# A change to a kernel

A Trainium2 kernel in raw Bass. Each change is traced through the code before it is run; then its result is given, and at the end why.

## The inputs

From the reference program:

~~~python
D_MODEL = 1024
BATCH = 1
SEQ = 1024
DEPTH = 1
DEC_BATCH = 8
DEC_SEQ = 8
PAST_LEN = 2048
PAGE_SIZE = 128
MIX_WIDTH = D_MODEL
DA_WIDTH = MIX_WIDTH // 2
DA_HEAD_DIM = 64
DA_HEADS = DA_WIDTH // (2 * DA_HEAD_DIM)
HG_WIDTH = MIX_WIDTH - DA_WIDTH
HG_EXPAND = 128
HG_HEADS = HG_WIDTH // HG_EXPAND
HG_DV = HG_WIDTH // HG_HEADS
HG_CHUNK = 64
Q_BLOCK = 128
N_GROUPS = 4
EXPERTS_PER_GROUP = 4
N_EXPERTS = N_GROUPS * EXPERTS_PER_GROUP
TOP_K_INNER = 2
EXPERT_FF = D_MODEL // 4
IN_COLS = 3 * DA_WIDTH + 4 * HG_WIDTH
EPS = 1e-6
NEG_INF = -1e30
kernel_name = "hymba_diffattn_hgrn2_hiermoe_step"
~~~

The reference program's inputs, by name, type and shape:

~~~text
x_prompt: float32 [1, 1024, 1024]
x_sample: float32 [8, 8, 1024]
cache_k: float32 [1, 160, 128, 4, 128]
cache_v: float32 [1, 160, 128, 4, 128]
state_hgrn: float32 [1, 8, 4, 128, 128]
page_table: int32 [8, 16]
norm1_w: float32 [1, 1024]
w_in: float32 [1, 1024, 3584]
q_norm_w: float32 [1, 64]
k_norm_w: float32 [1, 64]
lambda_q1: float32 [1, 64]
lambda_k1: float32 [1, 64]
lambda_q2: float32 [1, 64]
lambda_k2: float32 [1, 64]
subln_w: float32 [1, 128]
hg_lb: float32 [2, 512]
hg_norm_w: float32 [1, 128]
w_out: float32 [1, 1024, 1024]
norm2_w: float32 [1, 1024]
w_router_grp: float32 [1, 1024, 4]
b_router_grp: float32 [1, 4]
w_router_exp: float32 [1, 1024, 16]
b_router_exp: float32 [1, 16]
w_gate: float32 [1, 16, 1024, 256]
w_up: float32 [1, 16, 1024, 256]
w_down: float32 [1, 16, 256, 1024]
~~~

## The kernel

This version passes the check below. Parts that the changes do not touch are left out, as marked.

~~~python
from contextlib import ExitStack
import concourse.bass as bass
from concourse import mybir
F32 = mybir.dt.float32
F32R = mybir.dt.float32r
I32 = mybir.dt.int32
U8 = mybir.dt.uint8
ALU = mybir.AluOpType
ACT = mybir.ActivationFunctionType
AX = mybir.AxisListType
D = 1024
KD = D // 128
SEQ = 1024
NT = SEQ // 128
DB, DS = 8, 8
NS = DB * DS
TOK = SEQ + NS
TILES = NT + 1
GROUPS = [(0, 384), (384, 384), (768, 320)]
HEADS = 4
PAGE = 128
PAGES = 16
PG = 4
NPG = PAGES // PG
NE, NG, EG = 16, 4, 4
# ... lines 26 to 38 left out
class Steps:
    def __init__(self, eng, sem):
        self.eng, self.sem, self.n, self.turn, self.per = eng, sem, 0, 0, 0
    def __call__(self, ins):
        ins.then_inc(self.sem, 1)
        self.n += 1
    def wait(self):
        self.eng.wait_ge(self.sem, self.turn * self.per + self.n)
    def begin(self, turn, per):
        self.turn, self.per, self.start = turn, per, self.n
    def end(self, turns):
        assert self.n - self.start == self.per, (self.n - self.start, self.per)
        self.n = self.start + turns * self.per
        self.turn, self.per = 0, 0
# ... lines 53 to 59 left out
        sb = lambda n, s, dt=F32: ctx.enter_context(nc.sbuf_tensor(n, s, dt))
        m.ident = sb("ident", [128, 128])
# ... lines 62 to 75 left out
        m.qbd = sb("qbd", [128, HEADS, DB, 32])
        m.kS = sb("kS", [128, HEADS, NS])
# ... lines 78 to 82 left out
        m.ps = ctx.enter_context(nc.psum_tensor("ps", [128, 8, 512], F32))
# ... lines 84 to 105 left out
def scope(nc, ctx):
    sb = lambda n, s, dt=F32: ctx.enter_context(nc.sbuf_tensor(n, s, dt))
    made = []
    def sem(n):
        made.append(ctx.enter_context(nc.semaphore(n)))
        return made[-1]
    sem.made = made
# ... lines 113 to 118 left out
def norm_phase(nc, a, m):
    with ExitStack() as ctx:
        sb, sem = scope(nc, ctx)
# ... lines 122 to 136 left out
        act_step = sem("n_act_step")
        dve_step = sem("n_dve_step")
# ... lines 139 to 187 left out
        def _(sp):
            def load(t, u, free):
                if free is not None:
                    sp.wait_ge(xs_ready, free)
                n = 128 if not isinstance(t, int) or t < NT else NS
                src = xp[t, :, :] if n == 128 else a.x_sample.rearrange("b t d -> (b t) d")
                sp.dma_start(xb[0:n, u, :], src).then_inc(x_in[u], 16)
# ... lines 195 to 289 left out
def proj_phase(nc, a, out, m):
# ... lines 291 to 294 left out
    with ExitStack() as ctx:
        sb, sem = scope(nc, ctx)
# ... lines 297 to 309 left out
        gate, sp_gate = sem("p_gate"), sem("p_sp_gate")
# ... lines 311 to 406 left out
def attention_phase(nc, a, out, m):
# ... lines 408 to 410 left out
    with ExitStack() as ctx:
        sb, sem = scope(nc, ctx)
# ... lines 413 to 415 left out
        P = sb("a_P", [128, 2, SEQ])
# ... lines 417 to 421 left out
        nmx = sb("a_nmx", [128, 2])
# ... lines 423 to 431 left out
        v_in = sem("a_v_in")
# ... lines 433 to 438 left out
        kt_done, kt_ready = sem("a_kt_done"), sem("a_kt_ready")
        stored = sem("a_stored")
        saved = sem("a_saved")
        scored, max_ready, exp_done = sem("a_scored"), sem("a_max_ready"), sem("a_exp_done")
        a_ready, at_done, at_ready, av_done = sem("a_a_ready"), sem("a_at_done"), sem("a_at_ready"), sem("a_av_done")
        o_squared, o_meaned, o_read, ro_ready = (sem(n) for n in ("a_o_squared", "a_o_meaned", "a_o_read", "a_ro_ready"))
        head_done = sem("a_head_done")
        dve_step = sem("a_dve_step")
        old_sems, m.old_sems = m.old_sems, sem.made
        block = ctx.enter_context(nc.Block())
        flat = m.ps[:, :, :].rearrange("p b n -> p (b n)")
# ... lines 450 to 493 left out
        def _(pe):
# ... lines 495 to 504 left out
            def head(h, prepare_next):
# ... lines 506 to 509 left out
                last.then_inc(kt_done, 1)
                pe.wait_ge(kt_ready, h + 1)
# ... lines 512 to 523 left out
                def score(i):
                    L = (i + 1) * 128
                    for mm in range(2):
                        if i:
                            pe.wait_ge(exp_done, h * 16 + 2 * i - 1 + mm)
                        for c in range(0, L, 512):
                            w0 = min(512, L - c)
                            last = pe.matmul(m.ps[:, 2 * mm + c // 512, 0:w0],
                                             qT[64 * mm:64 * mm + 64, i * 128:i * 128 + 128],
                                             kT[64 * mm:64 * mm + 64, c:c + w0], start=True, stop=True)
                        last.then_inc(scored, 1)
                score(0)
                for i in range(NT):
# ... lines 537 to 549 left out
                    if i == 0:
                        pe.wait_ge(v_in, h * 16 + 16)
# ... lines 552 to 554 left out
                    last.then_inc(av_done, 1)
# ... lines 556 to 567 left out
        def _(act):
# ... lines 569 to 576 left out
            def norms(h):
                for n, (rr, banks) in enumerate(((rq, (0, 1, 2)), (rk, (3, 4, 5)))):
# ... lines 579 to 583 left out
                    act.activation(rr[:, :], rr[:, :], ACT.Exp, scale=-0.5).then_inc(r_ready[n], 1)
            def head(h, last):
                def round_w(n):
                    act.wait_ge(w_in, h * NZ * 16 + n * 16 + 16)
                    act.activation(wh[:, n % 2, :, :], w[:, :, :], ACT.Copy).then_inc(w_rounded, 1)
                def read_unit(q):
# ... lines 590 to 593 left out
                    act.activation(zs[:, c0:c0 + w0], m.ps[:, 7, 0:w0], ACT.Copy).then_inc(z_read, 1)
                def read_o(g):
                    act.wait_ge(av_done, h * NT + 4 * g + 4)
# ... lines 597 to 599 left out
                def exps(i):
                    L = (i + 1) * 128
                    for mm in range(2):
                        act.wait_ge(max_ready, h * 16 + 2 * i + mm + 1)
                        act.activation(P[:, mm, 0:L], flat[:, 1024 * mm:1024 * mm + L], ACT.Exp,
                                       bias=nmx[:, mm:mm + 1], accum_out=l[:, mm:mm + 1]).then_inc(exp_done, 1)
                exps(0)
                for i in range(NT):
                    act.wait_ge(at_done, h * NT + i + 1 + 1)
                    L = (i + 1) * 128
                    act.activation(AT[:, 0:L], flat[:, 2048:2048 + L], ACT.Copy).then_inc(at_ready, 1)
# ... lines 611 to 631 left out
                act.activation(ro[:, :], ro[:, :], ACT.Exp, scale=-0.5).then_inc(ro_ready, 1)
# ... lines 633 to 638 left out
        def _(dve):
# ... lines 640 to 649 left out
            def head(h, prepare_next):
                dve.wait_ge(stored, h * 32 + 1)
                dve.wait_ge(kt_done, h + 1)
                for g in range(2):
                    step(dve.tensor_copy(kt[:, 4 * g:4 * g + 4, :], m.ps[:, 3 + g, :].rearrange("p (t e) -> p t e", t=4)))
                dve.tensor_copy(kt[0:NS, NT, :], m.ps[0:NS, 5, 0:128]).then_inc(kt_ready, 1)
                def maxes(i):
                    L = (i + 1) * 128
                    for mm in range(2):
                        dve.wait_ge(scored, h * 16 + 2 * i + mm + 1)
                        d = flat[:, 1024 * mm + L - 128:1024 * mm + L]
                        step(dve.tensor_tensor(d, d, m.causal[:, :], ALU.add))
                        step.wait()
                        dve.tensor_reduce(nmx[:, mm:mm + 1], flat[:, 1024 * mm:1024 * mm + L], AX.X, ALU.max,
                                          negate=True).then_inc(max_ready, 1)
# ... lines 665 to 669 left out
                for i in range(NT):
                    L = (i + 1) * 128
                    dve.wait_ge(exp_done, h * 16 + 2 * i + 2)
                    step(dve.reciprocal(r[:, :], l[:, :]))
                    step.wait()
                    step(dve.tensor_tensor(r[:, :], r[:, :], m.coef[:, :], ALU.mult))
                    step.wait()
                    dve.wait_ge(at_done, h * NT + i + 1)
                    step(dve.tensor_scalar(A[:, 0:L], P[:, 0, 0:L], r[:, 0:1], None, ALU.mult))
                    step.wait()
                    dve.scalar_tensor_tensor(A[:, 0:L], P[:, 1, 0:L], r[:, 1:2], A[:, 0:L],
                                             ALU.mult, ALU.add).then_inc(a_ready, 1)
# ... lines 682 to 695 left out
def hgrn_phase(nc, a, out, m):
    RL = 4
# ... lines 698 to 701 left out
    with ExitStack() as ctx:
        sb, sem = scope(nc, ctx)
# ... lines 704 to 715 left out
        X = sb("h_X", [128, RL, TOK])
# ... lines 717 to 720 left out
        S = sb("h_S", [128, NT + 1, 128])
# ... lines 722 to 725 left out
        v_in = sem("h_v_in")
# ... lines 727 to 730 left out
        sub_done, exp_done, x_ready, level_done, level_read = (sem(f"h_{n}") for n in (
# ... lines 732 to 739 left out
        gate, gate_pool = sem("h_gate"), sem("h_gate_pool")
        iota_done, setup_step, dve_step = sem("h_iota_done"), sem("h_setup_step"), sem("h_dve_step")
        old_sems, m.old_sems = m.old_sems, sem.made
        block = ctx.enter_context(nc.Block())
        flat = m.ps[:, :, :].rearrange("p b n -> p (b n)")
        def heads(eng, prepare, head, steps=None, per=0):
# ... lines 746 to 762 left out
        def _(sp):
# ... lines 764 to 772 left out
            def head(h, load_next_z):
                sp.wait_ge(o_done, h + 1)
                sp.sem_inc(sp_gate, 1)
                sp.dma_start(v[:, 0:NT, :], zi[h, :, :, :]).then_inc(v_in, 16)
                sp.dma_start(v[0:NS, NT, :], m.zi[h, SEQ:TOK, :]).then_inc(v_in, 16)
# ... lines 778 to 785 left out
        def _(pool):
            for s in old_sems:
                pool.sem_clear(s)
            pool.iota(si[:, :], [[0, 128]], base=0, channel_multiplier=1).then_inc(iota_done, 1)
            pool.iota(ti[:, :], [[1, 128]], base=0, channel_multiplier=0).then_inc(iota_done, 1)
            pool.memset(S[:, 0, :], 0.0).then_inc(iota_done, 1)
            pool.memset(keep[:, :], 1.0).then_inc(iota_done, 1)
            pool.wait_ge(iota_done, 4)
            pool.memset(keep[:, 0:SEQ].rearrange("p (n c) -> p n c", c=128)[:, :, 0:1], 0.0).then_inc(iota_done, 1)
            pool.memset(keep[:, SEQ:TOK].rearrange("p (n c) -> p n c", c=DS)[:, :, 0:1], 0.0).then_inc(iota_done, 1)
            def head(h, _):
# ... lines 797 to 802 left out
                for lv in range(LEVELS):
                    u = lv % RL
                    pool.wait_ge(exp_done, h * LEVELS + lv + 1)
# ... lines 806 to 819 left out
        def _(pe):
            pe.sem_inc(o_done, 1)
            with pe.Fori(0, HEADS) as h:
# ... lines 823 to 829 left out
                pe.wait_ge(v_in, h * 32 + 32)
# ... lines 831 to 862 left out
                for n in range(DB):
                    pe.matmul(m.ps[:, 2, n * DS:n * DS + DS], Ss[:, n, :], qe[:, SEQ + n * DS:SEQ + n * DS + DS],
# ... lines 865 to 869 left out
                for o, s0, n0 in ((3 * 512, 0, 512), (6 * 512, 512, 512), (7 * 512, 1024, NS)):
                    last = pe.matmul(flat[:, o:o + n0], m.ones[:, :], so[:, s0:s0 + n0], start=True, stop=True)
                last.then_inc(o_meaned, 1)
        @block.scalar
        def _(act):
# ... lines 875 to 877 left out
            def open_gates(h):
                if not (isinstance(h, int) and h == 0):
# ... lines 880 to 887 left out
            def decays(h):
                act.wait_ge(b_ready, h + 1)
                bp = b[:, 0:SEQ].rearrange("p (n c) -> p n c", c=128)[:, :, 127:128]
                bs = b[:, SEQ:TOK].rearrange("p (n c) -> p n c", c=DS)[:, :, DS - 1:DS]
                act.activation(eB[:, 0:NT].unsqueeze(2), bp, ACT.Exp)
                act.activation(eB[:, NT:NT + DB].unsqueeze(2), bs, ACT.Exp)
                act.activation(eb[:, :], b[:, :], ACT.Exp).then_inc(eb_ready, 1)
                act.wait_ge(kd_sub, h + 1)
                act.activation(kd[:, :], kd[:, :], ACT.Exp).then_inc(kd_exp, 1)
            def head(h, last):
                for lv in range(LEVELS):
                    wd = TOK if lv < SAMPLE_LEVELS else SEQ
                    act.wait_ge(sub_done, h * LEVELS + lv + 1)
                    act.activation(E[:, lv % RL, 0:wd], E[:, lv % RL, 0:wd], ACT.Exp).then_inc(exp_done, 1)
# ... lines 902 to 905 left out
                for bk, s0, n0 in OG:
                    act.activation(oT[:, s0:s0 + n0], m.ps[:, bk, 0:n0], ACT.Copy)
# ... lines 908 to 912 left out
                for bk, (_, s0, n0) in zip((3, 6, 7), OG):
                    ins = act.activation(ro[:, s0:s0 + n0], m.ps[:, bk, 0:n0], ACT.Ln, bias=m.eps[:, :])
                ins.then_inc(o_read, 1)
                act.wait_ge(o_read, h + 1 + 1)
                act.activation(ro[:, :], ro[:, :], ACT.Exp, scale=-0.5).then_inc(ro_ready, 1)
            open_gates(0)
            decays(0)
            with act.Fori(0, HEADS - 1) as h:
# ... lines 921 to 923 left out
        def _(dve):
            step = Steps(dve, dve_step)
# ... lines 926 to 935 left out
            def prepare(h):
                dve.wait_ge(sig["f"], h + 1 + 1)
                step(dve.tensor_scalar(f[:, :], f[:, :], m.lb1[:, bass.ds(h, 1)], m.lb[:, bass.ds(h, 1)], ALU.mult, ALU.add))
                step.wait()
                dve.sem_inc(f_ready, 1)
                step(dve.tensor_scalar(kk[:, :], f[:, :], -1.0, 1.0, ALU.mult, ALU.add))
# ... lines 942 to 944 left out
                if isinstance(h, int):
                    dve.wait_ge(iota_done, 6)
                dve.tensor_tensor_scan(b[:, :], keep[:, :], lf[:, :], 0.0, ALU.mult, ALU.add).then_inc(b_ready, 1)
                dve.wait_ge(b_ready, h + 1)
                for c0, c1, c in ((0, SEQ, 128), (SEQ, TOK, DS)):
# ... lines 950 to 957 left out
            def head(h, prepare_next):
                def collect(lv):
                    dve.wait_ge(level_done, h * NL + lv + 1)
                    if lv:
                        dve.wait_ge(level_read, h * NL + lv)
                    dve.sem_inc(gate, 1)
                    u = lv % 2
                    mk = mask[:, lv, :].unsqueeze(1).to_broadcast([128, 4, 128])
                    for g2 in range(2):
                        last = dve.copy_predicated(AT[:, 4 * g2:4 * g2 + 4, :], mk,
                                                   m.ps[:, 2 * u + g2, :].rearrange("p (t n) -> p t n", t=4))
                    if lv in SL:
                        last = dve.copy_predicated(AT[0:NS, NT, 0:NS], mask[0:NS, lv, 0:NS], m.ps[0:NS, 4 + u, 0:NS])
                    last.then_inc(level_read, 1)
                dve.wait_ge(v_in, h * 32 + 32)
# ... lines 973 to 979 left out
                collect(0)
# ... lines 981 to 984 left out
                for t in range(NT):
                    ins = dve.scalar_tensor_tensor(S[:, t + 1, :], S[:, t, :], eB[:, t:t + 1],
                                                   flat[:, 3072 + t * 128:3200 + t * 128], ALU.mult, ALU.add)
                    step(ins)
                    step.wait()
                dve.sem_inc(s_ready, 1)
                for lv in range(1, NL):
                    collect(lv)
# ... lines 993 to 996 left out
                for n in range(DB):
                    step(dve.scalar_tensor_tensor(Sn[:, n, :], Ss[:, n, :], eB[:, NT + n:NT + n + 1],
                                                  flat[:, 2048 + n * 128:2176 + n * 128], ALU.mult, ALU.add))
                step.wait()
# ... lines 1001 to 1007 left out
            def masks():
                setup = Steps(dve, setup_step)
                setup(dve.tensor_tensor(xi[:, :], si[:, :], ti[:, :], ALU.bitwise_xor))
                setup(dve.tensor_tensor(gt[:, :], ti[:, :], si[:, :], ALU.is_gt))
                setup(dve.tensor_tensor(mask[:, LEVELS, :], ti[:, :], si[:, :], ALU.is_equal))
                setup.wait()
                setup(dve.tensor_scalar(sh[:, :], si[:, :], 3, None, ALU.logical_shift_right))
                setup.wait()
                setup(dve.tensor_tensor(bmask[:, :], sh[0:NS, 0:DB], ti[0:NS, 0:DB], ALU.is_equal))
                setup.wait()
                for lv in range(LEVELS):
                    setup(dve.tensor_scalar(sh[:, :], xi[:, :], lv, None, ALU.logical_shift_right))
                    setup.wait()
                    setup(dve.scalar_tensor_tensor(mask[:, lv, :], sh[:, :], 1, gt[:, :], ALU.is_equal, ALU.mult))
                    setup.wait()
            def prepare_first(h):
                prepare(h)
                if isinstance(h, int):
                    masks()
# ... lines 1027 to 1046 stand in the diff
        C = sb("d_C", [128, 2, 32])
        cmask = sb("d_cmask", [128, DS])
        pr = sb("d_pr", [128, 1], I32)
        tq = sb("d_tq", [128, 1], I32)
        tk = sb("d_tk", [128, DS], I32)
        tqf = sb("d_tqf", [128, 1])
        mx = sb("d_mx", [128, 2])
        nmx = sb("d_nmx", [128, 1])
        l = sb("d_l", [128, 2])
        r = sb("d_r", [128, 1])
# ... lines 1057 to 1125 stand in the diff
            pool.memset(pat1[:, :], 0.0).then_inc(iota_done, 1)
            pool.iota(pr[:, :], [[0, 1]], base=0, channel_multiplier=1).then_inc(iota_done, 1)
            pool.iota(tk[:, :], [[1, DS]], base=0, channel_multiplier=0).then_inc(iota_done, 1)
            pool.wait_ge(iota_done, 4)
            for p, base in ((pat0, 0), (pat1, -DS)):
                v = p[:, :].rearrange("p (h t) -> p h t", h=HEADS)
                pool.affine_select(out=v, in_=v, compare_op=ALU.not_equal, fill=1.0, base=base,
# ... lines 1133 to 1255 stand in the diff
            act.activation(ro[:, :, :], mean, ACT.Ln, bias=m.eps[:, :]).then_inc(o_read, 1)
            act.wait_ge(o_read, 1)
            act.activation(ro[:, :, :], ro[:, :, :], ACT.Exp, scale=-0.5).then_inc(ro_ready, 1)
# ... lines 1259 to 1264 stand in the diff
            setup.wait()
            setup(dve.tensor_copy(tqf[:, :], tq[:, :]))
# ... lines 1267 to 1340 stand in the diff
def mix_phase(nc, a, m):
    NR = NG + NE
    with ExitStack() as ctx:
        sb, sem = scope(nc, ctx)
        wst = sb("m_wst", [128, 2, D])
        woh, wol = sb("m_woh", [128, KD, D], F32R), sb("m_wol", [128, KD, D], F32R)
        mh, ml = sb("m_mh", [128, 2, KD, 128], F32R), sb("m_ml", [128, 2, KD, 128], F32R)
        xT = sb("m_xT", [128, 2, KD, 128])
        wr = sb("m_wr", [128, KD, NR])
        br = sb("m_br", [128, NR])
        xb = sb("m_xb", [128, 2, D])
        hs = sb("m_hs", [128, 2, D])
        ss = sb("m_ss", [128, 2])
        LG = sb("m_LG", [128, TILES, NR])
        place = sb("m_place", [128, TILES, EG])
        gm, gz, tm, v1, v2, w1, w2 = (sb(f"m_{n}", [128, TILES]) for n in ("gm", "gz", "tm", "v1", "v2", "w1", "w2"))
# ... lines 1357 to 1360 left out
        before = sb("m_before", [128, 128])
# ... lines 1362 to 1376 left out
        gate = sem("m_gate")
# ... lines 1378 to 1381 left out
        act_step, dve_step, pool_step = sem("m_act_step"), sem("m_dve_step"), sem("m_pool_step")
        shifted, exp_done, v_diff, exp2_done = (sem(f"m_{n}") for n in ("shifted", "exp_done", "v_diff", "exp2_done"))
# ... lines 1384 to 1421 left out
        def _(pool):
            step = Steps(pool, pool_step)
            def do(ins):
                step(ins)
                step.wait()
            def split_mix(t):
                u, n = t % 2, rows(t)
                if t >= 2:
                    pool.wait_ge(mixed, 2 * (t - 1))
                    pool.sem_inc(gate, 1)
# ... lines 1432 to 1437 left out
            for e in range(EG):
                do(pool.memset(place[:, :, e:e + 1], float(EG - e)))
# ... lines 1440 to 1454 left out
            for p in (m.pos1, m.pos2):
                for t in range(TILES):
                    n = rows(t)
                    pool.indirect_dma_start(m.slot_rows, bass.IndirectOffsetOnAxis(ap=p[0:n, t:t + 1], axis=0),
# ... lines 1459 to 1462 left out
        def _(pe):
# ... lines 1464 to 1477 left out
            def route(t):
                u, n = t % 2, rows(t)
                pe.wait_ge(hs_ready, t + 1)
                for b in range(2):
                    if t >= 1:
                        pe.wait_ge(evacuated, 2 * (t - 1) + b + 1)
                    for c in range(4):
                        k = 4 * b + c
                        ins = pe.transpose(m.ps[:, 4 + b, c * 128:c * 128 + n], hs[0:n, u, k * 128:k * 128 + 128],
                                           m.ident[0:n, 0:n])
# ... lines 1488 to 1502 left out
            def turn_rows():
                pe.wait_ge(rows_in, 16)
                pe.transpose(m.ps[:, 2, 0:SLOTS], rows_t[:, :], m.ident[0:SLOTS, 0:SLOTS]).then_inc(rows_done, 1)
# ... lines 1506 to 1513 left out
        def _(act):
            load_ln_exp(nc, act)
            for k in range(KD):
                act.wait_ge(wo_in[k % 2], (k // 2 + 1) * 16)
                act.activation(woh[:, k, :], wst[:, k % 2, :], ACT.Copy).then_inc(w_rounded, 1)
            step = Steps(act, act_step)
            for t in range(TILES):
# ... lines 1521 to 1526 left out
                step.wait()
                step(act.activation(ss[0:n, u:u + 1], ss[0:n, u:u + 1], ACT.Ln, scale=1.0 / D, bias=m.eps[0:n, :]))
                step.wait()
                step(act.activation(ss[0:n, u:u + 1], ss[0:n, u:u + 1], ACT.Exp, scale=-0.5))
                step.wait()
                act.activation(hs[0:n, u, :], m.Y[0:n, t, :], ACT.Copy, scale=ss[0:n, u:u + 1]).then_inc(hs_ready, 1)
            act.wait_ge(shifted, 1)
            act.activation(t4[:, :, :], t4[:, :, :], ACT.Exp).then_inc(exp_done, 1)
            act.wait_ge(v_diff, 1)
            act.activation(w2[:, :], w2[:, :], ACT.Exp).then_inc(exp2_done, 1)
        @block.vector
        def _(dve):
            step = Steps(dve, dve_step)
            def add_x(t):
                u, n = t % 2, rows(t)
                dve.wait_ge(x_in[u], (t // 2 + 1) * 16)
                for b in range(2):
                    dve.wait_ge(mixed, 2 * t + b + 1)
                    c = slice(b * 512, b * 512 + 512)
                    dve.tensor_tensor(m.Y[0:n, t, c], m.ps[0:n, 2 * u + b, :], xb[0:n, u, c], ALU.add).then_inc(h_ready, 1)
# ... lines 1547 to 1551 left out
            for t in range(TILES):
# ... lines 1553 to 1563 left out
                dve.tensor_tensor(LG[0:n, t, :], m.ps[0:n, 6 + u, 0:NR], br[0:n, :], ALU.add).then_inc(logits, 1)
            dve.wait_ge(logits, TILES)
            wide = lambda x: x[:, :].unsqueeze(2).to_broadcast([128, TILES, EG])
            def do(ins):
                step(ins)
                step.wait()
# ... lines 1570 to 1579 left out
            dve.wait_ge(exp_done, 1)
# ... lines 1581 to 1631 left out
def moe_phase(nc, a, out, m):
    FC = FF // 128
    EW = KD * 2 * FF
    with ExitStack() as ctx:
        sb, sem = scope(nc, ctx)
# ... lines 1637 to 1665 left out
        def _(sp):
            def load(e, r):
                sp.dma_start(up_w[:, r, :, 0:FF], wg_d[e, :, :, :]).then_inc(w_in[r], 16)
                sp.dma_start(up_w[:, r, :, FF:2 * FF], wu_d[e, :, :, :]).then_inc(w_in[r], 16)
                sp.dma_start(down_w[:, FC * r:FC * r + FC, :], wd_d[e, :, :, :]).then_inc(w_in[r], 16)
# ... lines 1671 to 1688 left out
        def _(pool):
            def gather(i, u, turn):
# ... lines 1691 to 1693 left out
                pool.tensor_copy(idx[:, u:u + 1], m.slot_tok[:, bass.ds(i, 1)]).then_inc(idx_ready, 1)
                pool.wait_ge(idx_ready, i + 1)
                pool.sem_inc(pool_gate, 1)
                pool.indirect_dma_start(xg[:, u, :], None, m.hn_rows,
                                        bass.IndirectOffsetOnAxis(ap=idx[:, u:u + 1], axis=0)).then_inc(x_in[u], 16)
# ... lines 1699 to 1705 left out
            for t in range(TILES):
# ... lines 1707 to 1709 left out
                for j, p in enumerate((m.pos1, m.pos2)):
                    pool.indirect_dma_start(back[0:n, s, j, :], None, m.expert_rows,
                                            bass.IndirectOffsetOnAxis(ap=p[0:n, t:t + 1], axis=0)).then_inc(back_in[s], 16)
# ... lines 1713 to 1790 left out
        def _(act):
# ... lines 1792 to 1794 left out
            def rest(i, u, turn):
                act.wait_ge(h_turned, i + 1)
                act.activation(hT[:, u, :], m.ps[:, 4 + u, 0:FF], ACT.Copy).then_inc(ht_ready, 1)
# ... lines 1798 to 1800 left out
                act.activation(oE[:, u, 0:512], m.ps[:, 6, :], ACT.Copy).then_inc(o_left, 1)
# ... lines 1802 to 1895 left out
~~~

## The check

Each version is built for the chip and then run in the instruction-level simulator with its race detector on. The run must end, and the outputs must be finite and agree with the reference within bounds. A version can fail by a data race, a semaphore race, a deadlock, NaN or inf, wrong values, a read of memory that it has not written, or a refusal by the build. The simulator fills memory that was never written with NaN and refuses most reads of bytes that still belong to an earlier tile.

## Change 1, to the kernel above

~~~diff
--- before.py
+++ after.py
@@ -1027,20 +1027,20 @@
             heads(dve, prepare_first, head, step, 18)
 def decode_phase(nc, a, out, m):
     KEYS = PAGES * PAGE
+    KR = 3
     with ExitStack() as ctx:
         sb, sem = scope(nc, ctx)
         pt = sb("d_pt", [1, DB * PAGES], I32)
-        K = sb("d_K", [128, 2, PG, 512])
+        K = sb("d_K", [128, KR, PG, 512])
         V = sb("d_V", [128, 2, PAGES, 512])
         Vn = sb("d_Vn", [DS, 2, 512])
         sN = sb("d_sN", [128, DS])
-        KT = sb("d_KT", [128, 2, HEADS, PG * PAGE])
-        qb = sb("d_qb", [128, 2, HEADS, 32])
-        kb = sb("d_kb", [128, 2, HEADS, DS])
+        KT = sb("d_KT", [128, 16, PAGES, 32])
+        q4 = sb("d_q4", [128, 4, HEADS, DB, 32])
         P = sb("d_P", [128, 2, KEYS + DS])
         PT = sb("d_PT", [128, 2, PG * 128])
         PTn = sb("d_PTn", [DS, 128])
-        O = sb("d_O", [128, 512])
+        O = sb("d_O", [128, 128])
         pat0 = sb("d_pat0", [128, 32])
         pat1 = sb("d_pat1", [128, 32])
         pat = sb("d_pat", [128, 32])
@@ -1057,69 +1057,58 @@
         oS = sb("d_oS", [128, HEADS, NS])
         so = sb("d_so", [128, HEADS, NS])
         ro = sb("d_ro", [128, HEADS, NS])
-        gate = sem("d_gate")
-        pt_in = sem("d_pt_in")
-        k_in = [sem("d_k_in0"), sem("d_k_in1")]
-        v_in = [sem("d_v_in0"), sem("d_v_in1")]
-        kt_done = sem("d_kt_done")
-        kt_ready = [sem("d_kt_ready_even"), sem("d_kt_ready_odd")]
-        qb_ready, scored, max_ready, exp_done, c_ready = (sem(f"d_{n}") for n in (
-            "qb_ready", "scored", "max_ready", "exp_done", "c_ready"))
+        pt_in, q4_in = sem("d_pt_in"), sem("d_q4_in")
+        k_in = [sem(f"d_k_in{n}") for n in range(KR)]
+        v_in = [sem(f"d_v_in{n}") for n in range(2 * NPG)]
+        vn_in = [sem("d_vn_in0"), sem("d_vn_in1")]
+        kt_ready, scored, new_scores_read = sem("d_kt_ready"), sem("d_scored"), sem("d_new_scores_read")
+        max_ready, exp_done, c_ready = sem("d_max_ready"), sem("d_exp_done"), sem("d_c_ready")
         pt_done, pt_ready, new_done, new_read = (sem(f"d_{n}") for n in ("pt_done", "pt_ready", "new_done", "new_read"))
-        av_done, acc_ready, picked, o_ready = (sem(f"d_{n}") for n in ("av_done", "acc_ready", "picked", "o_ready"))
+        group_done, av_done, acc_ready, picked, o_ready = (sem(f"d_{n}") for n in (
+            "group_done", "av_done", "acc_ready", "picked", "o_ready"))
         o_squared, o_meaned, o_read, ro_ready = (sem(f"d_{n}") for n in ("o_squared", "o_meaned", "o_read", "ro_ready"))
-        iota_done, setup_step, dve_step, act_step = (sem(f"d_{n}") for n in (
-            "iota_done", "setup_step", "dve_step", "act_step"))
+        iota_done, setup_step, dve_step = sem("d_iota_done"), sem("d_setup_step"), sem("d_dve_step")
         block = ctx.enter_context(nc.Block())
         flat = m.ps[:, :, :].rearrange("p b n -> p (b n)")
         kc = a.cache_k[0, :, :, :, :].rearrange("n p h e -> n p (h e)")
         vc = a.cache_v[0, :, :, :, :].rearrange("n p h e -> n p (h e)")
-        S_NEW, PT_NEW, OT = m.ps[:, 4, 0:DS], m.ps[0:DS, 4, 128:256], m.ps[:, 7, 0:HEADS * DS]
-        VROUND = (PAGES + 1) * 16
-        def requests(eng, unit):
-            unit(0, 0, None)
-            with eng.Fori(0, DB // 2 - 1) as i:
-                unit(i * 2 + 1, 1, i)
-                unit(i * 2 + 2, 0, i)
-            unit(DB - 1, 1, DB // 2 - 1)
+        S_NEW, PT_NEW, OT = m.ps[:, 4, 0:DS], m.ps[0:DS, 4, 128:256], m.ps[:, 4, 256:256 + HEADS * DS]
+        ACC = m.ps[:, 7, 0:128]
         @block.sync
         def _(sp):
             sp.dma_start(pt[:, :], a.page_table.rearrange("(o b) n -> o (b n)", o=1)).then_inc(pt_in, 16)
+            for q in range(4):
+                for j in range(4):
+                    sp.dma_start(q4[32 * q:32 * q + 32, j, :, :, :], m.qbd[32 * j:32 * j + 32, :, :, :]).then_inc(q4_in, 16)
             sp.wait_ge(pt_in, 16)
             def page_numbers(b, g):
                 _, pages = nc.values_load_multi_w_load_instructions(
-                    pt[0:1, bass.ds(b * PAGES + g * PG, PG)], engines=[mybir.EngineType.SP], min_val=0,
+                    pt[0:1, b * PAGES + g * PG:b * PAGES + g * PG + PG], engines=[mybir.EngineType.SP], min_val=0,
                     max_val=a.cache_k.shape[1] - 1)
                 return pages
-            def load_keys(b, g, pages, early):
-                if not early or b * NPG + g >= 2:
-                    sp.wait_ge(kt_done, (b * NPG + g - 1) * HEADS)
-                    sp.sem_inc(gate, 1)
+            def load_keys(b, g):
+                n = b * NPG + g
+                pages = page_numbers(b, g)
+                if n >= KR:
+                    sp.wait_ge(kt_ready, n - KR + 1)
                 for j, page in enumerate(pages):
-                    sp.dma_start(K[:, g % 2, j, :], kc[page, :, :]).then_inc(k_in[g % 2], 16)
-            def load_values(u, g, pages):
+                    sp.dma_start(K[:, n % KR, j, :], kc[page, :, :]).then_inc(k_in[n % KR], 16)
+            def load_values(b, g):
+                pages = page_numbers(b, g)
+                if b >= 2:
+                    sp.wait_ge(group_done, (b - 2) * NPG + g + 1)
                 for j, page in enumerate(pages):
-                    sp.dma_start(V[:, u, g * PG + j, :], vc[page, :, :]).then_inc(v_in[u], 16)
-            def load(b, u, early):
-                pages = []
-                for g in range(2):
-                    pages.append(page_numbers(b, g))
-                    load_keys(b, g, pages[g], early)
-                if not early:
+                    sp.dma_start(V[:, b % 2, g * PG + j, :], vc[page, :, :]).then_inc(v_in[b % 2 * NPG + g], 16)
+            for g in range(NPG):
+                load_keys(0, g)
+            for b in range(DB):
+                if b >= 2:
                     sp.wait_ge(av_done, b - 1)
-                    sp.sem_inc(gate, 1)
-                for g in range(2):
-                    load_values(u, g, pages[g])
-                for g in range(2, NPG):
-                    more = page_numbers(b, g)
-                    load_keys(b, g, more, early)
-                    load_values(u, g, more)
-                sp.dma_start(Vn[:, u, :], out.v_sample[0, b, :, :, :].rearrange("t h e -> t (h e)")).then_inc(v_in[u], 16)
-            load(0, 0, True)
-            load(1, 1, True)
-            with sp.Fori(1, DB // 2) as i:
-                for u in range(2):
-                    load(i * 2 + u, u, False)
+                sp.dma_start(Vn[:, b % 2, :], out.v_sample[0, b, :, :, :].rearrange("t h e -> t (h e)")).then_inc(vn_in[b % 2], 16)
+                for g in range(NPG):
+                    load_values(b, g)
+                    if b + 1 < DB:
+                        load_keys(b + 1, g)
         @block.gpsimd
         def _(pool):
             pool.memset(pat0[:, :], 0.0).then_inc(iota_done, 1)
@@ -1133,123 +1122,105 @@
                                    pattern=[[-32, HEADS], [-1, DS]], channel_multiplier=1).then_inc(iota_done, 1)
         @block.tensor
         def _(pe):
-            def transpose_keys(b, g, h, first):
-                if h == 0:
-                    pe.wait_ge(k_in[g % 2], (b * 2 + g // 2 + 1) * PG * 16)
-                if not (first and g == 0 and h < 2):
-                    pe.wait_ge(kt_ready[h % 2], b * 8 + g * 2 + h // 2)
-                if not first and g == 0 and h == 0:
-                    pe.wait_ge(new_read, b)
-                for j in range(PG):
-                    ins = pe.transpose(m.ps[:, 4 + h % 2, j * 128:j * 128 + 128],
-                                       K[:, g % 2, j, h * 128:h * 128 + 128], m.ident[:, :])
-                ins.then_inc(kt_done, 1)
-            def score(b, u, g, h):
-                pe.wait_ge(kt_ready[h % 2], b * 8 + g * 2 + h // 2 + 1)
-                return pe.matmul(m.ps[32 * h:32 * h + 32, g, :], qb[:, u, h, :], KT[:, g % 2, h, :],
-                                 start=True, stop=True)
-            def transpose_map(b, u, g):
-                if g:
-                    pe.wait_ge(pt_ready, b * NPG + g)
-                else:
+            def score(b):
+                pe.wait_ge(kt_ready, b * NPG + NPG)
+                if b:
+                    pe.wait_ge(exp_done, b)
+                for j in range(4):
+                    for q in range(4):
+                        for h in range(HEADS):
+                            ins = pe.matmul(m.ps[32 * h:32 * h + 32, q, :], q4[32 * q:32 * q + 32, j, h, b, :],
+                                            KT[32 * q:32 * q + 32, 4 * h + j, :, :].rearrange("p g n -> p (g n)"),
+                                            start=(j == 0), stop=(j == 3))
+                if b >= 2:
+                    pe.wait_ge(o_ready, b)
+                for h in range(HEADS):
+                    ins = pe.matmul(m.ps[32 * h:32 * h + 32, 4, 0:DS], m.qbd[:, h, b, :],
+                                    m.kS[:, h, b * DS:b * DS + DS], start=True, stop=True)
+                ins.then_inc(scored, 1)
+            def transpose_map(b, g):
+                n = b * NPG + g
+                if n >= 2:
+                    pe.wait_ge(pt_ready, n - 1)
+                if g == 0:
                     pe.wait_ge(exp_done, b + 1)
-                    pe.wait_ge(o_ready, b + 1)
+                    pe.transpose(PT_NEW, P[:, b % 2, KEYS:KEYS + DS], m.ident[:, :]).then_inc(new_done, 1)
                 for j in range(PG):
                     p = (g * PG + j) * 128
-                    ins = pe.transpose(m.ps[:, 7, j * 128:j * 128 + 128], P[:, u, p:p + 128], m.ident[:, :])
+                    ins = pe.transpose(m.ps[:, 5 + n % 2, j * 128:j * 128 + 128], P[:, b % 2, p:p + 128], m.ident[:, :])
                 ins.then_inc(pt_done, 1)
-            def values(b, u, g):
-                pe.wait_ge(pt_ready, b * NPG + g + 1)
+            def values(b, g):
+                n = b * NPG + g
+                pe.wait_ge(pt_ready, n + 1)
+                pe.wait_ge(v_in[b % 2 * NPG + g], (b // 2 + 1) * PG * 16)
+                if g == 0 and b:
+                    pe.wait_ge(acc_ready, b)
                 for j in range(PG):
-                    pe.matmul(m.ps[:, 6, :], PT[:, g % 2, j * 128:j * 128 + 128], V[:, u, g * PG + j, :],
-                              start=(g == 0 and j == 0), stop=False)
-            def new_values(b, u):
-                pe.wait_ge(new_read, b + 2)
-                pe.matmul(m.ps[:, 6, :], PTn[:, :], Vn[:, u, :], start=False, stop=True).then_inc(av_done, 1)
-            def pick(b, u):
+                    for h in range(HEADS):
+                        ins = pe.matmul(m.ps[32 * h:32 * h + 32, 7, 0:128], PT[:, n % 2, j * 128 + 32 * h:j * 128 + 32 * h + 32],
+                                        V[:, b % 2, g * PG + j, h * 128:h * 128 + 128],
+                                        start=(g == 0 and j == 0), stop=False)
+                ins.then_inc(group_done, 1)
+            def new_values(b):
+                pe.wait_ge(new_read, b + 1)
+                pe.wait_ge(vn_in[b % 2], (b // 2 + 1) * 16)
+                for h in range(HEADS):
+                    ins = pe.matmul(m.ps[32 * h:32 * h + 32, 7, 0:128], PTn[:, 32 * h:32 * h + 32],
+                                    Vn[:, b % 2, h * 128:h * 128 + 128], start=False, stop=True)
+                ins.then_inc(av_done, 1)
+            def pick(b):
                 pe.wait_ge(acc_ready, b + 1)
                 pe.wait_ge(c_ready, b + 1)
-                for h in range(HEADS):
-                    ins = pe.matmul(m.ps[:, 7, h * DS:h * DS + DS], O[:, h * 128:h * 128 + 128],
-                                    C[:, u, h * DS:h * DS + DS], start=True, stop=True)
-                ins.then_inc(picked, 1)
-            def unit(b, u, i):
-                last = isinstance(b, int) and b == DB - 1
-                pe.wait_ge(qb_ready, b + 1)
-                if i is not None:
-                    pe.wait_ge(exp_done, b)
-                for g in range(1, NPG):
-                    for h in range(HEADS):
-                        transpose_keys(b, g, h, i is None)
-                        score(b, u, g - 1, h)
-                    if i is not None:
-                        if g == 1:
-                            pe.wait_ge(v_in[1 - u], i * VROUND + VROUND)
-                        else:
-                            values(b - 1, 1 - u, g - 2)
-                        transpose_map(b - 1, 1 - u, g - 1)
-                for h in range(HEADS):
-                    score(b, u, NPG - 1, h)
-                for h in range(HEADS):
-                    ins = pe.matmul(m.ps[32 * h:32 * h + 32, 4, 0:DS], qb[:, u, h, :],
-                                    kb[:, u, h, :], start=True, stop=True)
-                ins.then_inc(scored, 1)
-                if i is not None:
-                    pe.transpose(PT_NEW, P[:, 1 - u, KEYS:KEYS + DS], m.ident[:, :]).then_inc(new_done, 1)
-                    values(b - 1, 1 - u, 2)
-                    transpose_map(b - 1, 1 - u, 3)
-                if not last:
-                    for h in range(2):
-                        transpose_keys(b + 1, 0, h, False)
-                if i is not None:
-                    values(b - 1, 1 - u, 3)
-                    new_values(b - 1, 1 - u)
-                if not last:
-                    for h in range(2, HEADS):
-                        transpose_keys(b + 1, 0, h, False)
-                if i is not None:
-                    pick(b - 1, 1 - u)
-            for h in range(HEADS):
-                transpose_keys(0, 0, h, True)
-            requests(pe, unit)
-            pe.wait_ge(v_in[1], DB // 2 * VROUND)
-            pe.wait_ge(new_read, DB)
-            pe.wait_ge(exp_done, DB)
-            pe.transpose(PT_NEW, P[:, 1, KEYS:KEYS + DS], m.ident[:, :]).then_inc(new_done, 1)
-            for g in range(NPG):
-                transpose_map(DB - 1, 1, g)
-                values(DB - 1, 1, g)
-            new_values(DB - 1, 1)
-            pick(DB - 1, 1)
+                if b + 1 < DB:
+                    pe.wait_ge(new_scores_read, b + 2)
+                pe.matmul(OT, O[:, :], C[:, b % 2, :], start=True, stop=True).then_inc(picked, 1)
+            def second_half(b):
+                for g in (2, 3):
+                    transpose_map(b, g)
+                    values(b, g)
+                new_values(b)
+                pick(b)
+            pe.wait_ge(q4_in, 16 * 16)
+            for b in range(DB):
+                score(b)
+                if b:
+                    second_half(b - 1)
+                transpose_map(b, 0)
+                transpose_map(b, 1)
+                values(b, 0)
+                values(b, 1)
+            second_half(DB - 1)
             pe.wait_ge(o_squared, 1)
             pe.matmul(m.ps[:, 0, 0:HEADS * NS], m.ones[:, :], so[:, :, :].rearrange("p h t -> p (h t)"),
                       start=True, stop=True).then_inc(o_meaned, 1)
         @block.scalar
         def _(act):
             load_ln_exp(nc, act)
-            def keys(b, g):
-                for h in (1, 3):
-                    act.wait_ge(kt_done, b * 16 + g * 4 + h + 1)
-                    act.activation(KT[:, g % 2, h, :], m.ps[:, 5, :], ACT.Copy).then_inc(kt_ready[1], 1)
             def map_out(b, g):
-                act.wait_ge(pt_done, b * NPG + g + 1)
-                act.activation(PT[:, g % 2, :], m.ps[:, 7, :], ACT.Copy).then_inc(pt_ready, 1)
-            def unit(b, u, i):
-                for g in range(1, NPG):
-                    keys(b, g)
-                    if i is not None and g >= 2:
-                        map_out(b - 1, g - 1)
+                n = b * NPG + g
+                act.wait_ge(pt_done, n + 1)
+                if n >= 2:
+                    act.wait_ge(group_done, n - 1)
+                act.activation(PT[:, n % 2, :], m.ps[:, 5 + n % 2, :], ACT.Copy).then_inc(pt_ready, 1)
+            def exps(b):
                 act.wait_ge(max_ready, b + 1)
-                act.activation(P[:, u, 0:KEYS], flat[:, 0:KEYS], ACT.Exp, bias=nmx[:, :], accum_out=l[:, 0:1])
-                act.activation(P[:, u, KEYS:KEYS + DS], sN[:, :], ACT.Exp, bias=nmx[:, :],
+                if b >= 2:
+                    act.wait_ge(pt_done, (b - 1) * NPG)
+                by_page = P[:, b % 2, 0:KEYS].rearrange("p (g q k) -> p q g k", q=4, k=32)
+                act.activation(by_page, flat[:, 0:KEYS].rearrange("p (q g k) -> p q g k", q=4, k=32), ACT.Exp, bias=nmx[:, :],
+                               accum_out=l[:, 0:1])
+                act.activation(P[:, b % 2, KEYS:KEYS + DS], sN[:, :], ACT.Exp, bias=nmx[:, :],
                                accum_out=l[:, 1:2]).then_inc(exp_done, 1)
-                if not (isinstance(b, int) and b == DB - 1):
-                    keys(b + 1, 0)
-            keys(0, 0)
-            requests(act, unit)
-            for g in (1, 2):
-                map_out(DB - 1, g)
-            act.wait_ge(o_ready, DB + 1)
+            for b in range(DB):
+                if b:
+                    map_out(b - 1, 2)
+                    map_out(b - 1, 3)
+                exps(b)
+                map_out(b, 0)
+                map_out(b, 1)
+            map_out(DB - 1, 2)
+            map_out(DB - 1, 3)
+            act.wait_ge(o_ready, DB)
             act.activation(so[:, :, :], oS[:, :, :], ACT.Square).then_inc(o_squared, 1)
             act.wait_ge(o_meaned, 1)
             mean = m.ps[:, 0, 0:HEADS * NS].rearrange("p (h t) -> p h t", h=HEADS)
@@ -1259,6 +1230,42 @@
         @block.vector
         def _(dve):
             setup = Steps(dve, setup_step)
+            step = Steps(dve, dve_step)
+            def keys(b, g):
+                n = b * NPG + g
+                dve.wait_ge(k_in[n % KR], (n // KR + 1) * PG * 16)
+                if g == 0 and b:
+                    dve.wait_ge(scored, b)
+                i = K[:, n % KR, :, :].rearrange("p j (c k) -> p c j k", k=32)
+                dve.transpose(KT[:, :, g * PG:g * PG + PG, :], i).then_inc(kt_ready, 1)
+            def maximum(b):
+                dve.wait_ge(scored, b + 1)
+                step(dve.tensor_tensor(sN[:, :], S_NEW, cmask[:, :], ALU.add))
+                step.wait()
+                dve.sem_inc(new_scores_read, 1)
+                step(dve.tensor_reduce(mx[:, 0:1], flat[:, 0:KEYS], AX.X, ALU.max))
+                step(dve.tensor_reduce(mx[:, 1:2], sN[:, :], AX.X, ALU.max))
+                step.wait()
+                dve.tensor_reduce(nmx[:, :], mx[:, :], AX.X, ALU.max, negate=True).then_inc(max_ready, 1)
+            def sums(b):
+                dve.wait_ge(exp_done, b + 1)
+                step(dve.tensor_tensor(r[:, :], l[:, 0:1], l[:, 1:2], ALU.add))
+                step.wait()
+                step(dve.reciprocal(r[:, :], r[:, :]))
+                step.wait()
+                dve.tensor_scalar(C[:, b % 2, :], pat[:, :], r[:, :], None, ALU.mult).then_inc(c_ready, 1)
+                dve.wait_ge(new_done, b + 1)
+                if b:
+                    dve.wait_ge(av_done, b)
+                dve.tensor_copy(PTn[:, :], PT_NEW).then_inc(new_read, 1)
+            def collect(b):
+                dve.wait_ge(av_done, b + 1)
+                if b:
+                    dve.wait_ge(picked, b)
+                dve.tensor_copy(O[:, :], ACC).then_inc(acc_ready, 1)
+                dve.wait_ge(picked, b + 1)
+                dve.tensor_copy(oS[:, :, b * DS:b * DS + DS], OT.rearrange("p (h t) -> p h t", h=HEADS)).then_inc(o_ready, 1)
+            keys(0, 0)
             dve.wait_ge(iota_done, 6)
             setup(dve.tensor_scalar(tq[:, :], pr[:, :], DS - 1, None, ALU.bitwise_and))
             setup(dve.scalar_tensor_tensor(pat[:, :], pat1[:, :], m.coef[:, 1:2], pat0[:, :], ALU.mult, ALU.add))
@@ -1267,74 +1274,19 @@
             setup.wait()
             setup(dve.tensor_scalar(cmask[:, :], tk[:, :], tqf[:, :], NEG, ALU.is_gt, ALU.mult))
             setup.wait()
-            dve.sem_inc(o_ready, 1)
-            step = Steps(dve, dve_step)
-            def keys(b, g):
-                for h in (0, 2):
-                    dve.wait_ge(kt_done, b * 16 + g * 4 + h + 1)
-                    dve.tensor_copy(KT[:, g % 2, h, :], m.ps[:, 4, :]).then_inc(kt_ready[0], 1)
-            def queries(b, u):
-                dve.tensor_copy(kb[:, u, :, :], m.kS[:, :, bass.ds(b * DS, DS)])
-                dve.tensor_copy(qb[:, u, :, :], m.qbd[:, :, bass.ds(b, 1), :].squeeze(2)).then_inc(qb_ready, 1)
-            def map_out(b, g):
-                dve.wait_ge(pt_done, b * NPG + g + 1)
-                dve.tensor_copy(PT[:, g % 2, :], m.ps[:, 7, :]).then_inc(pt_ready, 1)
-            def new_map(b):
-                dve.wait_ge(new_done, b + 1)
-                dve.tensor_copy(PTn[:, :], PT_NEW).then_inc(new_read, 1)
-            def collect(b):
-                dve.wait_ge(av_done, b + 1)
-                dve.tensor_copy(O[:, :], m.ps[:, 6, :]).then_inc(acc_ready, 1)
-            def unit(b, u, i):
-                last = isinstance(b, int) and b == DB - 1
+            for g in range(1, NPG):
+                keys(0, g)
+            for b in range(DB):
+                maximum(b)
+                if b + 1 < DB:
+                    keys(b + 1, 0)
+                if b:
+                    collect(b - 1)
+                sums(b)
                 for g in range(1, NPG):
-                    keys(b, g)
-                    if i is not None and g == 1:
-                        map_out(b - 1, 0)
-                dve.wait_ge(scored, b + 1)
-                if i is not None:
-                    dve.wait_ge(new_done, b)
-                step(dve.tensor_tensor(sN[:, :], S_NEW, cmask[:, :], ALU.add))
-                if i is not None:
-                    new_map(b - 1)
-                step.wait()
-                if i is None:
-                    dve.sem_inc(new_read, 1)
-                step(dve.tensor_reduce(mx[:, 0:1], flat[:, 0:KEYS], AX.X, ALU.max))
-                step(dve.tensor_reduce(mx[:, 1:2], sN[:, :], AX.X, ALU.max))
-                step.wait()
-                dve.tensor_reduce(nmx[:, :], mx[:, :], AX.X, ALU.max, negate=True).then_inc(max_ready, 1)
-                if i is not None:
-                    map_out(b - 1, 3)
-                if not last:
-                    queries(b + 1, 1 - u)
-                    keys(b + 1, 0)
-                dve.wait_ge(exp_done, b + 1)
-                step(dve.tensor_tensor(r[:, :], l[:, 0:1], l[:, 1:2], ALU.add))
-                step.wait()
-                step(dve.reciprocal(r[:, :], r[:, :]))
-                step.wait()
-                dve.tensor_scalar(C[:, u, :], pat[:, :], r[:, :], None, ALU.mult).then_inc(c_ready, 1)
-                if i is not None:
-                    collect(b - 1)
-                    place(b - 1)
-            def place(b):
-                dve.wait_ge(picked, b + 1)
-                dve.tensor_copy(oS[:, :, bass.ds(b * DS, DS)], OT.rearrange("p (h t) -> p h t", h=HEADS)).then_inc(o_ready, 1)
-            queries(0, 0)
-            keys(0, 0)
-            unit(0, 0, None)
-            with dve.Fori(0, DB // 2 - 1) as i:
-                step.begin(i, 10)
-                unit(i * 2 + 1, 1, i)
-                unit(i * 2 + 2, 0, i)
-                step.end(DB // 2 - 1)
-            unit(DB - 1, 1, DB // 2 - 1)
-            new_map(DB - 1)
-            map_out(DB - 1, 0)
-            map_out(DB - 1, 3)
+                    if b + 1 < DB:
+                        keys(b + 1, g)
             collect(DB - 1)
-            place(DB - 1)
             dve.wait_ge(ro_ready, 1)
             dve.scalar_tensor_tensor(m.mixT[:, 0:HEADS, SEQ:TOK], oS[:, :, :], m.subw[:, :], ro[:, :, :],
                                      ALU.mult, ALU.mult)
~~~

### Trace

1. The diff, hunk by hunk.
 - Buffers: K goes from 2 to 3 slots, KT becomes [128,16,16,32], q4 is new, qb and kb go, and O shrinks to 128 columns.
 - Semaphores: `gate`, `kt_done`, `qb_ready` and `act_step` go. `q4_in`, three `k_in`, eight `v_in`, two `vn_in`, `new_scores_read` and `group_done` come.
 - PSUM: scores use banks 0-3. Bank 4 holds S_NEW (0:8), PT_NEW (128:256) and OT (256:288). Banks 5/6 hold map transposes and bank 7 holds ACC.
 - sync: q4 is built by 16 DMAs, and key and value loads are unrolled over b.
 - tensor: `score`, `transpose_map`, `values`, `new_values`, `pick` and the driver loop.
 - scalar: `map_out` and `exps`; the final wait is on `o_ready` DB.
 - vector: `keys` by 32x32 transpose, `maximum`, `sums` and `collect`; `dve.sem_inc(o_ready, 1)` is removed.

2. Space. K adds 8192 bytes, KT 16384 and q4 16384; qb, kb and O give back 1024, 256 and 1536. Growth is 38144 bytes per partition. The persistent tensors are partly left out, so no total can be formed.

3. Does the key layout match the scores? `K[...].rearrange("p j (c k) -> p c j k", k=32)` gives 16x4 blocks of 32. The Trainium skill's VectorE page says the Vector transpose works on independent 32x32 blocks. KT[32q+k, c, page, n] is therefore feature 32c+k of key 32q+n of that page. For c=4h+j, q4[32q+k, j, h, b] holds qbd[32j+k, h, b]. Summing j = 0..3 covers all 128 features, and `exps` permutes (q g k) into (g q k). The layout agrees.

4. Are row tiles mixed in a score bank? Output `m.ps[32*h:32*h+32, q, :]` uses bank q only with row tile q. Each bank and quadrant is one group started at j=0 and continued through j=3. Nothing else starts there meanwhile, so the accumulation holds.

5. q4: 16 DMAs of 16 make 256, and PE waits `16 * 16`. qbd comes from earlier phases under its old name. Every byte of q4 is covered by q and j in 0..3.

6. K ring. Load n=3 waits `kt_ready` 1, so `keys` on n=0 has finished. `keys` on n=3 waits `k_in[0]` at 2*64=128. For n=31, slot 1, the wait is 11*64, and eleven loads (1, 4, ..., 31) reach it. KT reuse for b waits `scored` b at g=0, which covers the later groups in Vector program order. This closes.

7. V and PT. For b=2, g=0 the load waits `group_done` 1. `values(2,0)` waits `v_in[0]` at 128, two loads of 64. `map_out` n=2 waits `group_done` 1, so PT slot 0 has been read. `transpose_map` n=2 waits `pt_ready` 1, so bank 5 has been copied. Vn for b=2 waits `av_done` 1. Slots are reused only after their readers finish.

8. First trip, b=0. `score(0)` waits `kt_ready` 4. Vector has run `keys(0,0..3)`, so `scored` becomes 1. `maximum(0)` raises `new_scores_read` and `max_ready`; `exps(0)` raises `exp_done` to 1. Maps 0 and 1 and their values follow. Vector runs `keys(1,0)`, `sums(0)` (fed by `new_done` 1), then `keys(1,1..3)`, bringing `kt_ready` to 8. Nothing blocks.

9. Trip b=1. `score(1)` has `kt_ready` 8 and `exp_done` 1, and the `o_ready` wait is skipped. `second_half(0)` ends in `pick(0)`, which needs `acc_ready` 1, `c_ready` 1 and `new_scores_read` 2. Vector's `sums(0)`, `maximum(1)` and `collect(0)` supply these. After `picked` 1, `collect(0)` copies OT and sets `o_ready` to 1.

10. Can PE write bank 4 during that OT copy? After `pick(0)`, `transpose_map(1,0)` waits `pt_ready` 3 and `exp_done` 2, then writes PT_NEW on partitions 0:8. `exp_done` 2 follows `maximum(1)`, which comes before `collect(0)` on Vector. No printed wait orders this write after the OT read. The bytes are disjoint, but bank 4 and quadrant 0 are shared. The Trainium skill's PSUM page calls such an overlap of two engines a collision. It depends on whether the accesses meet in time.

11. Trip b=2. `score(2)` first needs `kt_ready` 12. Vector after `collect(0)` runs `sums(1)` (`exp_done` 2, `new_done` 2, `av_done` 1), then `keys(2,1..3)`, so 12 arrives. `exp_done` 2 is met. The 64 page matmuls issue, then comes `if b >= 2: pe.wait_ge(o_ready, b)`, a wait for 2.

12. Who raises `o_ready` to 2? The only increment left is the end of `collect(b)`, and the initial `dve.sem_inc(o_ready, 1)` is gone. After `collect(0)` the count is 1. The second comes from `collect(1)`, which waits `picked` 2. That comes from `pick(1)`, inside `second_half(1)`, which the driver issues after `score(2)` on the same PE stream. PE waits for itself.

13. Can Vector escape? In trip b=2 its first call is `maximum(2)`, waiting `scored` 3, which `score(2)` raises only after the blocked wait. Vector stops before even reaching `collect(1)`. ACT may run `exps(1)` and maps 4 and 5, then waits for `pt_done` 7. Those two maps need `pt_done` 5 and 6, and `group_done` 3 and 4. No engine still running increments `o_ready`.

14. The final `act.wait_ge(o_ready, DB)` agrees with eight collects and no initial credit, so the counter does start without the extra one. The circular wait at `score(2)` is met on every schedule. The bank 4 overlap of step 10 comes earlier but is only possible, and its bytes are disjoint. The forecast is a hang, with PE held on `o_ready` at 2.

Verdict before the run: it deadlocks (chance of passing: 3 in 100).

### Result

The version failed with a data race.

~~~text
PsumBankConflict: PSUM bank conflict (core 0): DVE READ(ps) and the earlier PE WRITE(ps) both use PSUM bank 4, partitions 0-31, and nothing orders them: the earlier instruction is PE instruction #3511 and engine DVE is only synchronized with PE instructions through #3510.
Prior Instruction I-7859 :  PE Matmult wait:S[d_exp_done]>=2 out=[dt.float32@ps_set+2176:[[4096, 8], [1, 128]]] in=[dt.float32@ident_set:[[128, 128], [1, 128]], dt.float32@d_P_set+4104:[[4112, 128], [1, 8]]] start_tensor_calc=True stop_tensor_calc=True is_transpose=True tile_size=(128, 32) tile_position=(0, 0)  update:S[d_new_done]++1
Current Instruction I-9209 : DVE TensorCopy wait:S[d_picked]>=1 out=[dt.float32@d_oS_set:[[256, 128], [64, 4], [1, 8]]] in=[dt.float32@ps_set+2304:[[4096, 128], [1, 32]]]  update:S[d_o_ready]++1
~~~

## Trying a fix

Step 10 holds: PE I-7859, waiting d_exp_done>=2, writes PT_NEW for b=1; DVE I-9209 reads OT into d_oS in `collect(0)`. Both use bank 4, partitions 0-31. `transpose_map` lacks the `o_ready` wait; `score` instead waits one count too many (steps 11-13). Moving it cures both.

~~~diff
--- before.py
+++ after.py
@@ -1133,6 +1133,4 @@
                                             KT[32 * q:32 * q + 32, 4 * h + j, :, :].rearrange("p g n -> p (g n)"),
                                             start=(j == 0), stop=(j == 3))
-                if b >= 2:
-                    pe.wait_ge(o_ready, b)
                 for h in range(HEADS):
                     ins = pe.matmul(m.ps[32 * h:32 * h + 32, 4, 0:DS], m.qbd[:, h, b, :],
@@ -1144,4 +1142,6 @@
                     pe.wait_ge(pt_ready, n - 1)
                 if g == 0:
+                    if b:
+                        pe.wait_ge(o_ready, b)
                     pe.wait_ge(exp_done, b + 1)
                     pe.transpose(PT_NEW, P[:, b % 2, KEYS:KEYS + DS], m.ident[:, :]).then_inc(new_done, 1)
~~~

`transpose_map(b, 0)` now follows the OT copy of `collect(b - 1)`, which needs only `pick(b - 1)` and `maximum(b)`, both issued or fed before it, so no cycle forms. `score(b)` inherits the wait for `o_ready` b-1 through PE order, and `kt_ready` orders it after the PT_NEW copy. The final wait for DB still gets eight increments. No buffer grows. The remaining risk is a later value or race fault hidden until now. Chance of passing: 87 in 100.

The patched version passed the check.

The pass confirms both the new order in bank 4 and a count that PE can reach. It cures the fault, though no run tested either hunk alone and the patched version was not run on a chip. The wait also holds back the four page transposes of `transpose_map(b, 0)`, an overlap that only PT_NEW had to lose. The forecast's "needs only" is false: `keys(b + 1, 0)`, with its `k_in` wait, also precedes `collect(b - 1)` on Vector.

## Why change 1 failed

The deciding rule, borne out by the message and the Trainium skill's PSUM page, is that accesses of two engines to one bank and quadrant must be ordered, even at disjoint columns.

Before the change, `OT` lay in bank 7, away from `PT_NEW`, and `transpose_map` at g=0 waited `o_ready` b+1, a count that included the initial credit.

For the hang the rule is that an engine cannot wait for a count whose increment needs work issued later in its own stream.

A chip's result could be harmed, if the two accesses meet in time: per that page, an overlap raises an error, and a colliding read mostly gets wrong data.

The trace in hindsight. Step 14 went wrong, in its ranking. Step 10 had found the exact pair and seen that "No printed wait orders this write after the OT read", then left it as depending "on whether the accesses meet in time", and step 14 called it "only possible". The check includes a race detector, and the message shows that it objects to missing order whatever the columns, so the pair was a certain report.

The order of events was also printed. In the driver loop `second_half(0)` and then `transpose_map(1, 0)` are issued in trip b=1. The blocked `pe.wait_ge(o_ready, b)` is reached only in `score(2)`, a trip later. The transpose does not wait for anything that the hang withholds, so the race comes first.

Steps 11 to 13 hold by the code, but the failing run stopped before showing that hang. The patched version removed both faults at once, so its pass does not show the hang separately either.

To carry over. When a change moves a PSUM result into a bank that another result already uses, check that every two accesses by different engines to one quadrant of that bank are ordered, reads and writes alike, whatever the columns. Rank an unordered pair reached in an earlier trip above a hang reached later.
